# A change to a kernel

A Trainium2 kernel in raw Bass. Each change is traced through the code before it is run; then its result is given, and at the end why.

## The inputs

From the reference program:

~~~python
D_MODEL = 1024
BATCH = 1
SEQ = 256
DEPTH = 1
N_HEADS = 8
QK_NOPE_DIM = 64
QK_ROPE_DIM = 32
V_HEAD_DIM = 64
Q_LORA_RANK = 384
KV_LORA_RANK = 256
ROPE_BASE = 10000.0
Q_BLOCK = 128
QK_DIM = QK_NOPE_DIM + QK_ROPE_DIM
ATTN_WIDTH = N_HEADS * V_HEAD_DIM
CONV_CHANNELS = 512
CONV_KERNEL = 31
N_GROUPS = 4
EXPERTS_PER_GROUP = 8
TOP_K_IN_GROUP = 2
D_EXPERT = 128
EPS = 1e-6
SPLIT_POINTS = tuple(int(v) for v in np.cumsum([Q_LORA_RANK, KV_LORA_RANK, QK_ROPE_DIM, 2 * CONV_CHANNELS]))
IN_COLS = Q_LORA_RANK + KV_LORA_RANK + QK_ROPE_DIM + 2 * CONV_CHANNELS + 2 * D_MODEL
DEPTH_2 = 2
CHUNK = 64
N_MIXERS = 2
GDN_QK_HEADS = 8
GDN_V_HEADS = 16
GDN_HEAD_DIM = 128
GDN_QK_WIDTH = GDN_QK_HEADS * GDN_HEAD_DIM
GDN_V_WIDTH = GDN_V_HEADS * GDN_HEAD_DIM
GDN_CONV_CH = 2 * GDN_QK_WIDTH + GDN_V_WIDTH
GDN_IN_WIDTH = GDN_CONV_CH + GDN_V_WIDTH + 2 * GDN_V_HEADS
CONV_WIDTH = 4
FOX_HEADS = 16
FOX_HEAD_DIM = 64
FOX_WIDTH = FOX_HEADS * FOX_HEAD_DIM
def setup_inputs(seed=0):
    out = dict(first_inputs(seed))
    for name, value in second_inputs(seed + 1).items():
        if name != "x":
            out[name + "_2"] = value
    return out
def setup_inputs(seed=0):
    import zlib
    import numpy as np
    out = dict(_drawn_inputs(seed))
    spreads = {}
    factors = {'ada_b': 3.096,
     'norm1_g': 8.0,
     'norm2_g': 5.966,
     'q_norm_g': 8.0,
     'kv_norm_g': 8.0,
     'conv_b': 8.0,
     'conv_ln_g': 8.0,
     'conv_ln_b': 8.0,
     'router_group_b': 8.0,
     'router_expert_b': 8.0,
     'final_norm_g': 2.706,
     'ada_b_2': 3.192,
     'a_norm_w_2': 3.118,
     'b_qn_w_2': 8.0,
     'b_kn_w_2': 8.0,
     'b_f_bias_2': 27.64}
    for name, (base, spread) in spreads.items():
        noise = np.random.default_rng([zlib.crc32(name.encode()), seed]).standard_normal(out[name].shape)
        drawn = base * np.exp(spread * noise) if base else spread * noise
        out[name] = __import__('jax').numpy.asarray(drawn.astype(out[name].dtype))
    for name, factor in factors.items():
        out[name] = (out[name] * factor).astype(out[name].dtype)
    return out
~~~

## The kernel

This version passes the check below. Parts that the changes do not touch are left out, as marked.

~~~python
from contextlib import ExitStack
import numpy as np
import concourse.bass as bass
from concourse import mybir
F32 = mybir.dt.float32
F32R = mybir.dt.float32r
I32 = mybir.dt.int32
ALU = mybir.AluOpType
ACT = mybir.ActivationFunctionType
AXX = mybir.AxisListType.X
T = 256
# ... lines 12 to 21 stand in the diff
BLOCKS = ("eye", "big", "m0", "m1", "m2", "m3", "m4", "m5", "m0T")
CIDX = {n: i * 128 for i, n in enumerate(CONSTS)}
# ... lines 24 to 43 left out
def chunks():
    out = []
    def add(name, src, rows, *cols):
        out.append((name, src, rows, cols))
    def ada(a, b):
# ... lines 49 to 55 left out
    def halves(name, src, c0, c1, rows=D, n=256):
        for x, c in (("a", c0), ("b", c1)):
            add(name + x, src, (0, rows), (c, c + n))
# ... lines 59 to 73 left out
    for n, src, rows, c in (("wo", "w_o_attn", 512, 0), ("wco", "w_conv_out", 512, 0), ("wout0", "w_out", D, 0), ("wout1", "w_out", D, 512)):
# ... lines 75 to 77 left out
        if n == "wout1":
            ada(7, 9)
        add(n + "a", src, (0, rows), (c, c + w))
        add(n + "b", src, (0, rows), (c + w, c + 2 * w))
    ada(9, 10)
# ... lines 83 to 90 stand in the diff
                add(f"ada{j}" + "ab"[x], "ada_w", part[0], (512 * j, 512 * j + 512))
            else:
                add(f"ada2_{j // 6 - 2}_{j % 6}" + "ab"[x], f"ada_w_2.{j // 6 - 2}", *part)
# ... lines 94 to 116 left out
    return out
def sizes():
# ... lines 119 to 125 stand in the diff
        at += 128 * n
    return out, at
class Sig:
# ... lines 129 to 132 left out
    def up(self, key):
        self.done += 1
        assert self.place[key] == self.done, (key, self.done)
        return self.sem
    def at(self, key):
# ... lines 138 to 141 left out
    def wait_ge(self, sig, key):
        v = sig.at(key)
        if self.past.get(sig.sem.name, 0) < v:
            self.past[sig.sem.name] = v
            self.e.wait_ge(sig.sem, v)
# ... lines 147 to 153 left out
    for _ in gen:
# ... lines 155 to 160 left out
    for _ in main:
# ... lines 162 to 180 left out
                break
ORDER = [c[0] for c in chunks()]
# ... lines 183 to 195 stand in the diff
    return out
SPOT = ring_spots()
def before(n):
    lo, hi = SPOT[ORDER[n]]
    if ORDER[n][:2] == "ov":
        out = [f"ov{int(ORDER[n][2:]) - 4}"] if int(ORDER[n][2:]) > 3 else []
    else:
        out = [m for m in ORDER[n % NLOAD:n:NLOAD] if m[:2] != "ov"][-1:]
    for m in range(n - 1, max(-1, n - 40), -1):
        a, b = SPOT[ORDER[m]]
        if a < hi and lo < b:
# ... lines 207 to 213 stand in the diff
for _name, _k in (("g_mx", 1), ("g_d", 4), ("g_e", 4), ("g_s", 1), ("g_v", 1), ("g_oh", 4), ("g_ix", 4), ("g_mi", 1), ("pr", 32),
                  ("es", 8), ("e_mx", 1), ("e_d", 8), ("e_e", 8), ("e_s", 1), ("e_r", 1), ("pp", 8), ("v1", 1), ("o1", 8),
# ... lines 216 to 230 left out
G4, H2, K8 = range(4), range(2), range(8)
def build_program(nc, ins, out):
    ctx = ExitStack()
    with ctx:
        def sb(name, shape, dt=F32):
            return ctx.enter_context(nc.sbuf_tensor(name, shape, dt))
        def sig(name, events, by=1):
            return Sig(ctx.enter_context(nc.semaphore(name)), list(events), by)
# ... lines 239 to 249 left out
        tmpb = sb("tmpb", [128, 512])
# ... lines 251 to 257 stand in the diff
        xH2 = sb("xH2", [128, 8, T], F32R)
        xL2 = sb("xL2", [128, 8, T], F32R)
        wH2 = sb("wH2", [128, 2, 2048], F32R)
        wL2 = sb("wL2", [128, 2, 2048], F32R)
        with ExitStack() as part:
            def sb1(name, shape, dt=F32):
                return part.enter_context(nc.sbuf_tensor(name, shape, dt))
            A = sb1("arena", [128, 17408])
            St = sb1("St", [128, 4, 4, 128])
            vnw = sb1("vnw", [128, 2, 4, 128])
            Ein = sb1("Ein", [128, 4, 2, 128])
# ... lines 269 to 285 stand in the diff
            return cst[0:p, CIDX[name]:CIDX[name] + n]
# ... lines 287 to 290 left out
        def halves(a):
            return a.rearrange("p (q n) -> p q n", q=2)
        def fours(a):
            return a.rearrange("p (i n) -> p i n", i=4)
        def raw(name, kt=1):
            return ring[:, SPOT[name][0]:SPOT[name][1]].rearrange("p (k n) -> p k n", k=kt)
# ... lines 297 to 305 left out
        gat = A[:, 10872:14968].rearrange("p (k t) -> p k t", k=16)
        oT1 = A[:, 14968:15992].rearrange("p (k t) -> p k t", k=4)
        m1k = A[:, 0:512].rearrange("p (k t) -> p k t", k=2)
        yc = A[:, 3584:5632].rearrange("p (k t) -> p k t", k=8)
# ... lines 310 to 327 left out
        rowi = small[:, 600:608].bitcast(I32)
# ... lines 329 to 355 left out
        fx, fm, cum = s3(0), s3(1), s3(2)
        ncT = small[0:16, 320:576]
# ... lines 358 to 373 left out
        def loaded(name):
            if name[:2] == "ov":
                return l_over[int(name[2:]) % 4]
            return l_slot[ORDER.index(name) % NLOAD]
# ... lines 378 to 383 left out
        ada_acc = sig("ada_acc", [(j, k) for j in range(2, 24) for k in K8])
# ... lines 385 to 388 left out
        mod_d = sig("mod_d", [(u, i) for u in G4 for i in range((4, 2, 3, 2)[u])])
# ... lines 390 to 396 stand in the diff
        def lo_of(name, q):
            return lo_d if by_dve(name, q) else lo_p
# ... lines 399 to 414 left out
        at_qk, at_t, at_pv = sig("at_qk", K8), sig("at_t", K8), sig("at_pv", K8)
        at_max = sig("at_max", [(h, n) for h in K8 for n in range(3)])
        at_nrm = sig("at_nrm", [(h, n) for h in K8 for n in range(3)])
# ... lines 418 to 444 stand in the diff
        pj_t = sig("pj_t", [(*t, i) for t in TILES if t[1] != "z" for i in range(3)])
# ... lines 446 to 473 left out
        cs_a = sig("cs_a", [(g, q, n) for g in G4 for q in H2 for n in range(3)])
        PG = [("ao", g) for g in G4] + [("bo", g) for g in H2]
# ... lines 476 to 482 stand in the diff
        fp_h = sig("fp_h", [(g, n) for g in G4 for n in ("q", "z")])
# ... lines 484 to 490 left out
        def routed(name):
            at, k = ROUTE[name]
            a = small[:, at:at + 2 * k]
# ... lines 494 to 504 stand in the diff
                return lat_p, x
# ... lines 506 to 514 left out
        def freed_by(name):
            if name[:3] == "ada":
                j = int(name[3:-1]) if name[3] != "2" or name[4] != "_" else 12 + 6 * int(name[5]) + int(name[7])
# ... lines 518 to 530 stand in the diff
                while self.n < 4 * SPLIT.index(name) + 4:
                    self.go()
# ... lines 533 to 539 stand in the diff
                split.need(base + "a")
                for _ in range(4):
# ... lines 542 to 555 left out
        def tensor_program(e):
            pe = e.e
            freed = {b: () for b in range(8)}
            def bank(b):
                for s, key in freed[b]:
                    e.wait_ge(s, key)
                return banks[b]
            def until(b, *events):
                freed[b] = events
            def mm(o, l, r, start=True, stop=True):
                return pe.matmul(o, l, r, start=start, stop=stop, skip_group_check=True)
# ... lines 567 to 577 left out
            def parts(name, kt):
                i = SPLIT.index(name) % 2
                return (wH2[:, i, :].rearrange("p (k n) -> p k n", k=kt), wL2[:, i, :].rearrange("p (k n) -> p k n", k=kt))
            cols = []
# ... lines 582 to 609 left out
            def ada(j):
# ... lines 611 to 627 left out
            def linear3(base, u, done, keys, use, free, first=False):
                if first:
                    wh, wl = parts(base + "a", 8)
# ... lines 631 to 643 left out
                for j in range(2 if first else 0, 4):
                    name = base + "ab"[j // 2]
                    wh, wl = parts(name, 8)
# ... lines 647 to 657 left out
            def conv_in(x, n, ks):
                name = f"cv{x}" + "ab"[n]
                wh, wl = parts(name, 4)
# ... lines 661 to 793 left out
            def tiles4(base, at, src, ready):
                for x in range(2):
                    w = raw(base + "ab"[x], 4)
                    e.wait_ge(loaded(base + "ab"[x]), base + "ab"[x])
                    for j in range(4):
# ... lines 799 to 801 left out
                        for k in range(4):
                            for s, key in ready:
                                e.wait_ge(s, key)
                            i = mm(p[:, 256 * (j % 2):256 * (j % 2) + 256], w[:, k, 128 * j:128 * j + 128], src[:, k, :], k == 0, k == 3)
                        i.then_inc(wo_p.up(at + t))
# ... lines 807 to 809 left out
            def w_out():
                for t in range(8):
                    name = f"wout{t // 4}" + "ab"[t // 2 % 2]
                    w = raw(name, 8)
                    e.wait_ge(loaded(name), name)
# ... lines 815 to 823 stand in the diff
                        stat(1, t - 4, 6)
# ... lines 825 to 828 left out
            def route():
                w = raw("rt", 8)
                e.wait_ge(loaded("rt"), "rt")
# ... lines 832 to 854 left out
                mm(p[:, 8:12], C("ones"), oh[:, 1, :], False, True).then_inc(rt_p.up("rank"))
# ... lines 856 to 861 left out
            def gather():
                for k in range(8):
                    p = bank(3 + k % 4)
                    e.wait_ge(pick_d, (3, 1))
                    e.wait_ge(hk_d, (k // 4, 1))
# ... lines 867 to 878 stand in the diff
                e.wait_ge(pick_d, (4, 1))
# ... lines 880 to 882 left out
                i.then_inc(pick_p.up("w"))
                until(7, (rt_d, "ws"))
            def turn_pick(i):
# ... lines 886 to 890 left out
                m.then_inc(pick_p.up(i))
                until(7, (pick_a, i))
# ... lines 893 to 904 stand in the diff
                p = bank(2)
                e.wait_ge(hid_d, u)
# ... lines 907 to 918 stand in the diff
            def scatter(t, i):
# ... lines 920 to 922 left out
                e.wait_ge(pick_a, t // 2)
# ... lines 924 to 929 left out
            def decays():
                w = raw("ba", 8)
                e.wait_ge(loaded("ba"), "ba")
# ... lines 933 to 1148 left out
            def out_proj(name, g, u, last=False):
# ... lines 1150 to 1152 left out
                for n in range(8):
                    wn = f"{name}{g}" + "ab"[n // 4]
                    wh, wl = parts(wn, 4)
# ... lines 1156 to 1170 left out
            def forgets():
                w = raw("ff", 8)
                e.wait_ge(loaded("ff"), "ff")
                p = bank(3)
                for q in range(2):
# ... lines 1176 to 1198 stand in the diff
                wh, wl = parts(name, 8)
                for q in range(2):
                    p = bank(q)
                    r = slice(128 * q, 128 * q + 128)
                    for k in range(8):
                        e.wait_ge(lo_of(name, k // 2), (name, k // 2))
# ... lines 1205 to 1211 left out
                wh, wl = parts(name, 8)
# ... lines 1213 to 1223 left out
            def fox_project(g):
# ... lines 1225 to 1228 left out
                for i in range(2):
# ... lines 1230 to 1233 left out
                    if i == 0:
                        mm(p[:, :], C("blk1"), fsq[g % 2][:, 0:512]).then_inc(fp_p.up((g, "s0")))
                    else:
                        mm(p[:, :], C("blk1"), fsq[g % 2][:, 512:1024]).then_inc(fp_p.up((g, "s1")))
# ... lines 1238 to 1240 left out
            def fox_head(h):
                g, i, n = h // 4, h % 4, h % 2
                X = fqk[g % 2]
# ... lines 1244 to 1250 stand in the diff
                e.wait_ge(fp_h, (g, "q"))
# ... lines 1252 to 1306 left out
            weave(tiles4("wo", 0, oT1, [(at_o, 7)]), (gln, 1), (gad, 0.5))
            each(gln)
            weave(tiles4("wco", 8, cacc, [(cn_a, ("s", 3))]), (gad, 1))
# ... lines 1310 to 1316 left out
            for u in range(42):
# ... lines 1318 to 1325 left out
                if 1 <= u < 41:
# ... lines 1327 to 1333 stand in the diff
            warm(1, 5)
# ... lines 1335 to 1369 left out
        def scalar_program(e):
            act = e.e
            def fn(o, a, func, scale=1.0, bias=0.0):
                return act.activation(o, a, func, scale=scale, bias=bias)
            def cp(o, a, scale=1.0):
                return act.activation(o, a, ACT.Copy, scale=scale)
            def high():
# ... lines 1377 to 1385 stand in the diff
                        cp(wH2[:, n % 2, c], raw(name)[:, 0, c]).then_inc(hi_a.up((name, q)))
# ... lines 1387 to 1398 left out
            def root(u, b):
                e.wait_ge(stat_p, (u, 7))
                fn(rstd[:, 0, :], banks[b][:, 0:256], ACT.Ln, 1.0 / D, epsc).then_inc(root_a.up((u, 0)))
# ... lines 1402 to 1512 left out
            def high_tokens():
                for h in range(2):
                    for q in range(2):
                        e.wait_ge(hk_p, h)
                        cp(hkH[:, q, 512 * h:512 * h + 512], banks[3 + 2 * h + q][:, :]).then_inc(hk_a.up((h, q)))
            def gather():
                e.wait_ge(rt_d, "gd")
                fn(routed("g_e"), routed("g_d"), ACT.Exp).then_inc(xg_a.up("g"))
# ... lines 1521 to 1532 stand in the diff
                cp(flat(pickT[:, 2 * i:2 * i + n, :]), banks[7][:, 0:256 * n]).then_inc(pick_a.up(i))
            def silu_up(u):
                e.wait_ge(up_p, u)
                if u >= 2:
                    e.wait_ge(hid_d, u - 2)
                fn(silu[:, u % 2, :], banks[u % 2][:, 0:128], ACT.Silu).then_inc(sil_a.up(u))
            def turn_hid(u):
                e.wait_ge(tr_p, u)
                if u >= 2:
                    e.wait_ge(dn_p, u - 2)
                cp(hidT[:, u % 2, :], banks[2][:, 0:128]).then_inc(ht_a.up(u))
            def high_y(t):
                e.wait_ge(dn_p, 8 * t + 7)
# ... lines 1546 to 1754 left out
            def high_fox(g):
                for q in range(2):
                    e.wait_ge(fh_o, 8 * g + 4 * q + 3)
                    e.wait_ge(op_p, ("bo", g - 1, 7) if g else ("ao", 3, 7))
# ... lines 1759 to 1772 stand in the diff
                split.need(name)
# ... lines 1774 to 1869 left out
            fn(gat[:, :, :], gat[:, :, :], ACT.Sigmoid).then_inc(gate_a.up(0))
# ... lines 1871 to 1875 left out
            for k in range(8):
# ... lines 1877 to 1886 stand in the diff
                    gather_over(u - 8)
# ... lines 1888 to 1897 left out
            fn(rstd[:, 1, :], rstd[:, 1, :], ACT.Ln, 1.0 / D, epsc).then_inc(root_a.up((2, 2)))
            e.wait_ge(root_a, (2, 2))
            fn(rstd[:, 1, :], rstd[:, 1, :], ACT.Exp, -0.5).then_inc(root_a.up((2, 3)))
# ... lines 1901 to 1936 left out
        def vector_program(e):
# ... lines 1938 to 1940 left out
            def stt(o, a, s, b, op0, op1):
                return dve.scalar_tensor_tensor(o, a, s, b, op0, op1)
            def ts(o, a, s1, op0, s2=None, op1=None):
                return dve.tensor_scalar(o, a, s1, s2, op0) if op1 is None else dve.tensor_scalar(o, a, s1, s2, op0, op1)
            def cp(o, a):
                return dve.tensor_copy(o, a)
            def red(o, a, op):
                return dve.tensor_reduce(o, a, AXX, op)
            def minus(o, x, h):
                return tt(o, x, h.bitcast(F32), ALU.subtract)
# ... lines 1951 to 1965 left out
            def ada(j):
# ... lines 1967 to 2156 left out
            def gated(at):
                for t in range(8):
                    yield
                    if t % 2:
                        e.wait_ge(gate_a, 0)
                        e.wait_ge(wo_p, at + t)
                        p = banks[(t // 2) % 4]
                        for j in (t - 1, t):
                            g = gat[:, at + j, :]
                            tt(g, p[:, 256 * (j % 2):256 * (j % 2) + 256], g, ALU.mult).then_inc(wo_d.up(at + j))
            def add_x(u, n, p, gate, at=None):
                at = 256 * (n % 2) if at is None else at
                stt(xT[:, n, :], p[:, at:at + 256], adaT[:, gate + n:gate + n + 1], xT[:, n, :],
                    ALU.mult, ALU.add).then_inc(x_d.up((u, n)))
            def w_out():
# ... lines 2172 to 2178 stand in the diff
            def low_tokens(h):
                for q in range(2):
                    e.wait_ge(hk_a, (h, q))
                    c = slice(512 * h, 512 * h + 512)
                    minus(hkL[:, q, c], banks[3 + 2 * h + q][:, :], hkH[:, q, c]).then_inc(hk_d.up((h, q)))
            def route():
# ... lines 2185 to 2273 left out
                after("rows")
# ... lines 2275 to 2280 stand in the diff
            def gated_up(u):
# ... lines 2282 to 2285 left out
                stt(hid[:, u % 2, :], silu[:, u % 2, :], wsl[:, u:u + 1], banks[u % 2][:, 128:256], ALU.mult, ALU.mult).then_inc(hid_d.up(u))
            def low_y(t):
                for j in range(2):
# ... lines 2289 to 2291 left out
                    minus(ysL[:, 512 * j:512 * j + 512], banks[3 + 2 * (t % 2) + j][:, :], ysH[:, 512 * j:512 * j + 512]).then_inc(y_d.up((t, j)))
# ... lines 2293 to 2506 left out
            def out_proj(name, g, u, gate, last=False):
                for n in range(8):
# ... lines 2509 to 2516 left out
                    else:
                        e.wait_ge(*((oa_d, (name, g - 1, n)) if g else (x_d, ("s" if u == 3 else u - 1, n))))
                        stt(xT[:, n, :], banks[n % 2][:, 0:256], adaT[:, gate + n:gate + n + 1], xT[:, n, :],
                            ALU.mult, ALU.add).then_inc(oa_d.up((name, g, n)))
# ... lines 2521 to 2537 stand in the diff
                name = f"fvz{g}a"
                split.need(name)
# ... lines 2540 to 2651 left out
            e.wait_ge(norm_h, (0, 7))
            e.wait_ge(at_o, 7)
            for k in range(8):
                stt(hT[:, k, :], xT[:, k, :], modA[:, k:k + 1], rstd[:, 0, :], ALU.mult, ALU.mult).then_inc(norm_d.up((1, k, "y")))
# ... lines 2656 to 2669 stand in the diff
                if 2 <= u and (u - 2) % 8 == 7:
# ... lines 2671 to 2728 left out
        def gpsimd_program(e):
            pool = e.e
            def minus(o, x, h):
                return pool.tensor_tensor(o, x, h.bitcast(F32), ALU.subtract)
# ... lines 2733 to 2741 left out
            def normed(u, shift):
                for k in range(8):
                    e.wait_ge(norm_d, (u, 7 if u else k, "l"))
                    pool.tensor_scalar(hT[:, k, :], hT[:, k, :], shift(k), None, ALU.add).then_inc(norm_h.up((u, k)))
# ... lines 2746 to 2754 left out
            def load_over(j):
                name = f"ov{j}"
# ... lines 2757 to 2762 stand in the diff
            last = [None]
            def finish():
                t, last[0] = last[0], None
                if t:
# ... lines 2767 to 2770 left out
                    if n == "z":
                        if g >= 2:
                            e.wait_ge(cs_d, (g - 2, "o1"))
                        elif g == 1:
                            e.wait_ge(ada_col, 23)
                        else:
                            e.wait_ge(dec_p, 0)
# ... lines 2778 to 2808 left out
            def back(g):
                def faded(c):
                    at = 32 * (c % 2) + 16 * (c // 2) + 4 * g
# ... lines 2812 to 2877 left out
            for x in range(2):
                if x:
                    split.need("cv1b")
                for k in range(4 * x, 4 * x + 4):
                    e.wait_ge(norm_d, (0, k, "l"))
                    pool.tensor_scalar(hT[:, k, :], hT[:, k, :], adaT[:, k:k + 1], None, ALU.add).then_inc(norm_h.up((0, k)))
# ... lines 2884 to 2890 left out
            each(gx_)
# ... lines 2892 to 2901 stand in the diff
            e.wait_ge(dn_p, 39)
# ... lines 2903 to 2931 left out
        def sync_program(e):
            sp = e.e
            def load(n):
                name = ORDER[n]
                if name[:2] == "ov":
                    return
                off, k = PLACE[name]
                for m in before(n):
                    for s, key in freed_by(m):
                        e.wait_ge(s, key)
                if SPOT[name][1] > FIRST and name not in EARLY:
# ... lines 2943 to 2950 stand in the diff
            sp.dma_start(vec[:, :], ins["vec"]).then_inc(l_vec.up(0), 16)
# ... lines 2952 to 2954 left out
            sp.dma_start(cst[:, 0:256], ins["cst"][:, 0:256]).then_inc(l_cst.up(0), 16)
            sp.dma_start(xT[:, :, :], ins["xT"]).then_inc(l_x.up(0), 16)
            for n in range(3, len(ORDER)):
                load(n)
                if ORDER[n] == "gt0b":
                    sp.dma_start(cst[:, 256:NCONST], ins["cst"][:, 256:NCONST]).then_inc(l_cst2.up(0), 16)
# ... lines 2961 to 2966 left out
        def _(e):
            sync_program(Lane(e))
        @block.tensor
        def _(e):
            tensor_program(Lane(e))
        @block.scalar
        def _(e):
            scalar_program(Lane(e))
        @block.vector
        def _(e):
            vector_program(Lane(e))
        @block.gpsimd
        def _(e):
# ... lines 2980 to 3015 left out
def layout(inputs):
    a = {k: np.asarray(v) for k, v in inputs.items()}
    def cols(x):
# ... lines 3019 to 3048 left out
    exw = np.empty((32, 128, 3072), np.float32)
    for i in range(32):
        g, e = divmod(i, 8)
        up = np.concatenate([tiled(a["expert_w_gate"][0, g, e]), tiled(a["expert_w_up"][0, g, e])], 2)
# ... lines 3053 to 3060 left out
def kernel(**inputs):
# ... lines 3062 to 3065 left out
    ins = {n: nc.dram_tensor(f"in_{n}", x.shape, mybir.dt.from_np(x.dtype), kind="ExternalInput").ap()
# ... lines 3067 to 3072 left out
~~~

## The check

Each version is built for the chip and then run in the instruction-level simulator with its race detector on. The run must end, and the outputs must be finite and agree with the reference within bounds. A version can fail by a data race, a semaphore race, a deadlock, NaN or inf, wrong values, a read of memory that it has not written, or a refusal by the build. The simulator fills memory that was never written with NaN and refuses most reads of bytes that still belong to an earlier tile.

## Change 1, to the kernel above

~~~diff
--- before.py
+++ after.py
@@ -12,10 +12,11 @@
 D = 1024
 EPS = 1e-6
 RING = 20480
-LONG = 26624
+LONG = 28672
+OVER = 37888
 FIRST = 8192
 LATE = 6144
-NLOAD = 8
+NLOAD = 12
 BIG = 1.0e30
 NEG = -3.0e38
 CONSTS = ("ident", "ones", "blkU", "blk1", "triU", "sel0", "sel1", "fox", "perm", "iota")
@@ -83,8 +84,12 @@
     add("rt", "router", (0, D), (0, 36))
     h = 0
     for u in range(40):
-        add(f"ex{u}" if u < 32 else f"ov{u - 32}", "expert", None, (0, 3072))
-        while h < 28 and 10 * h <= 7 * u + 10:
+        if u < 32:
+            add(f"ex{u}", "expert", None, (0, 2048))
+            add(f"dn{u}", "expert", None, (2048, 3072))
+        else:
+            add(f"ov{u - 32}", "expert", None, (0, 3072))
+        while u and h < 28 and 8 * h <= 7 * u + 1:
             j, x = 10 + h // 2, h % 2
             part = (512 * x, 512 * x + 512), (512 * (j % 6), 512 * (j % 6) + 512)
             if j < 12:
@@ -119,7 +124,7 @@
     at, out = 0, {}
     for name, source, rows, cols in chunks():
         if source == "expert":
-            out[name] = (0, 3072)
+            out[name] = (0, cols[0][1] - cols[0][0])
             continue
         n = sum(b - a for a, b in cols) * ((rows[1] - rows[0]) // 128 if rows else 1)
         out[name] = (at, n)
@@ -183,13 +188,23 @@
 PLACE, _TOTAL = sizes()
 WIDE = ORDER[ORDER.index("woa"):ORDER.index("gqk0a")]
 EARLY = ("ada3a", "ada1a", "ada3b", "rt")
-SPLIT = [n for n in ORDER if PLACE[n][1] == 2048 and n[:3] != "ada" and n[0] not in "uw"]
+SPLIT = [n for n in ORDER if n[:2] == "ov" or PLACE[n][1] == 2048 and n[:3] != "ada" and n[0] not in "uw"]
+def expert_spots():
+    four = (0, 3072, RING, RING + 3072)
+    out = {f"ex{u}": four[u % 4] for u in range(32)}
+    out.update((f"dn{u}", four[u % 4] + 2048) for u in range(32))
+    out.update((f"ov{j}", (LONG, LONG + 3072, LONG + 6144, *four, LONG)[j]) for j in range(8))
+    for n in ORDER[ORDER.index("rt"):ORDER.index("ov0")]:
+        if n[:3] == "ada":
+            out[n] = 6144 if n[-1] == "a" else RING + 6144
+    return {**out, "gqk0a": 0, "gqk0b": 6144, "ba": 2048}
+EXPERTS = expert_spots()
 def ring_spots():
     out, at = {}, 0
     for name in ORDER:
         k = PLACE[name][1]
-        at = {"ada3a": RING, "wob": 0, "ada4a": FIRST, "wout0a": 6144, "wout0b": 0, "ada7a": FIRST, "wout1a": 2048, "ada9a": 16384, "rt": RING + 1024, "ex0": 0, "ada1b": 4096, "ov6": LONG - 3072, "ada2_1_5b": 10240, "ov7": RING}.get(name, at)
-        if at + k > (LONG if name in EARLY or "ex4" in out and name in WIDE else RING if name in WIDE else FIRST if "gt3b" not in out else LATE):
+        at = {"ada3a": RING, "wob": 0, "ada4a": FIRST, "wout0a": 6144, "wout0b": 0, "ada7a": FIRST, "wout1a": 2048, "ada9a": 16384, "rt": RING + 1024, "ada1b": 4096, **EXPERTS}.get(name, at)
+        if name not in EXPERTS and at + k > (LONG if name in EARLY else RING if name in WIDE else FIRST if "gt3b" not in out else LATE):
             at = 0
         out[name] = (at, at + k)
         at += k
@@ -207,7 +222,9 @@
             out.append(ORDER[m])
     return out
 def by_dve(name, q):
-    if name[:2] in ("cv", "in") or name[0] in "ab":
+    if name[:2] == "ex":
+        return q == 3 and name != "ex0"
+    if name[:2] in ("cv", "in", "ov") or name[0] in "ab":
         return q % 2 == 1
     return q == 3 and (name[0] == "f" or name[:4] == "gqk0")
 ROUTE, _n = {}, 72
@@ -251,7 +268,7 @@
         tmpc = sb("tmpc", [128, 512])
         sqn = sb("sqn", [128, 512])
         with ExitStack() as part:
-            ring = part.enter_context(nc.sbuf_tensor("ring", [128, LONG], F32))
+            ring = part.enter_context(nc.sbuf_tensor("ring", [128, OVER], F32))
         sb("ring_start", [128, LATE])
         ogH = sb("ogH", [128, 4, T], F32R)
         ogL = sb("ogL", [128, 4, T], F32R)
@@ -269,17 +286,16 @@
             sz = sb1("sz", [128, 4, 256])
         with ExitStack() as part:
             sb1("ring_end", [128, LONG - RING])
-            xg = sb1("xg", [128, 8, 640])
+            xg = sb1("xg", [128, 8, 512])
             hkH = sb1("hkH", [128, 2, D], F32R)
             hkL = sb1("hkL", [128, 2, D], F32R)
             pick = sb1("pick", [128, 2, 640], F32R)
             pickT = sb1("pickT", [128, 5, T], F32R)
             ysH = sb1("ysH", [128, D], F32R)
             ysL = sb1("ysL", [128, D], F32R)
-            silu = sb1("silu", [128, 2, 128])
-            hid = sb1("hid", [128, 2, 128])
-            hidT = sb1("hidT", [128, 2, 128])
             wsl = sb1("wsl", [128, 40])
+        silu, hid = ((tmpb[:, 256 * i:256 * i + 256]).rearrange("p (n t) -> p n t", n=2) for i in range(2))
+        hidT = tmpc[:, 0:256].rearrange("p (n t) -> p n t", n=2)
         accs = [sz[:, 2 * i:2 * i + 2, :].rearrange("p i n -> p (i n)") for i in range(2)]
         banks = [ctx.enter_context(nc.psum_tensor(f"bank{i}", [128, 512], F32)) for i in range(8)]
         def C(name, p=128, n=128):
@@ -390,7 +406,7 @@
         r2_d = sig("r2_d", ["g", 0, 1, 2])
         norm_d = sig("norm_d", [(u, k, n) for u in G4 for k, n in ([(k, "y") for k in K8] if u == 1 else AHEAD if u else sum(HALVES, []))] + [(4, k, "y") for k in K8])
         norm_a = sig("norm_a", [(u, k) for u in G4 for k in K8])
-        norm_h = sig("norm_h", [(u, k) for u in (0, 2, 3) for k in K8])
+        norm_h = sig("norm_h", [(u, k) for u in range(4) for k in K8])
         hi_a = sig("hi_a", [(n, q) for n in SPLIT for q in G4])
         lo_d = sig("lo_d", [(n, q) for n in SPLIT for q in G4 if by_dve(n, q)])
         lo_p = sig("lo_p", [(n, q) for n in SPLIT for q in G4 if not by_dve(n, q)])
@@ -418,27 +434,26 @@
         at_exp = sig("at_exp", [(h, n) for h in K8 for n in H2])
         at_pt, at_o = sig("at_pt", K8), sig("at_o", K8)
         gate_a = sig("gate_a", [0])
-        wo_p, wo_d = sig("wo_p", range(16)), sig("wo_d", range(16))
-        yc_h = sig("yc_h", K8)
+        wo_p, wo_d = sig("wo_p", range(24)), sig("wo_d", range(16))
         cn_p = sig("cn_p", range(2))
         cn_d = sig("cn_d", [("c", n) for n in G4] + [("n", n) for n in G4])
         cn_a = sig("cn_a", [("q", n) for n in G4] + ["ln", "e"] + [("s", n) for n in G4])
-        wu_p = sig("wu_p", K8)
         x_d = sig("x_d", [(u, k) for u in (1, 2, "s", 3, 4) for k in K8])
         oa_d = sig("oa_d", [(n, g, k) for n, g in (("ao", 0), ("ao", 1), ("ao", 2), ("bo", 0)) for k in K8])
         U40 = range(40)
         hk_p = sig("hk_p", H2)
-        hk_a, hk_d = (sig(n, [(h, q) for h in H2 for q in H2]) for n in ("hk_a", "hk_d"))
+        hk_a = sig("hk_a", [(h, q) for h in H2 for q in H2])
+        hk_d = sig("hk_d", [(h, q) for h in H2 for q in H2] + [("g", t, h) for t in range(5) for h in H2])
         rt_p, rt_d = sig("rt_p", ["lg", "rank"]), sig("rt_d", STEPS)
         pick_d = sig("pick_d", [(t, q) for t in range(5) for q in H2])
         pick_p, pick_a = sig("pick_p", ["w", 0, 1, 2, "o0", "o1"]), sig("pick_a", [0, 1, 2, "o0", "o1"])
-        xg_p, xg_a = sig("xg_p", K8), sig("xg_a", ["g", 0, 1, 2, 3, 4, 5, "e", 6, 7])
+        xg_p, xg_a = sig("xg_p", K8), sig("xg_a", ["g", 0, 1, 2, 3, (0, 0), 4, 5, "e", 6, 7, (0, 1)] + [(t, h) for t in range(1, 5) for h in H2])
         up_p, sil_a, hid_d, tr_p, ht_a, dn_p = (sig(n, U40) for n in ("up_p", "sil_a", "hid_d", "tr_p", "ht_a", "dn_p"))
         y_a, y_d = (sig(n, [(t, j) for t in range(5) for j in H2]) for n in ("y_a", "y_d"))
         sc_p = sig("sc_p", [(t, i) for t in range(5) for i in G4])
         xt_d = sig("xt_d", [(t, n) for t in G4 for n in K8])
-        dec_p = sig("dec_p", range(3))
-        dec_d, dec_a = sig("dec_d", range(10)), sig("dec_a", range(7))
+        dec_p = sig("dec_p", range(6))
+        dec_d, dec_a = sig("dec_d", range(14)), sig("dec_a", range(10))
         pj_p = sig("pj_p", TILES)
         pj_a = sig("pj_a", TILES)
         pj_s = sig("pj_s", [(*t, i) for t in TILES for i in range(3)])
@@ -476,7 +491,6 @@
         op_a = sig("op_a", [(*p, q) for p in PG for q in H2])
         op_h = sig("op_h", [(*p, q) for p in PG for q in H2])
         op_p = sig("op_p", [(*p, n) for p in PG for n in K8])
-        fg_p, fg_d, fg_a = sig("fg_p", range(3)), sig("fg_d", range(4)), sig("fg_a", range(3))
         fp_p = sig("fp_p", [(g, n) for g in G4 for n in (0, 1, 2, 3, "v0", "v1", "s0", "s1", "z")])
         fp_a = sig("fp_a", [(g, n) for g in G4 for n in (1, 3, "q0", "l0", "e0", "q1", "l1", "e1", "z", "z1", "z2", "z3")])
         fp_d = sig("fp_d", [(g, n) for g in G4 for n in (0, 2, "v0", "v1", "n0", "n1")])
@@ -494,11 +508,10 @@
             return a if k == 1 else halves(a)
         def ada_name(j):
             return f"ada{j}" if j < 12 else f"ada2_{j // 6 - 2}_{j % 6}"
-        def under_split():
-            names = [n for n in WIDE if SPOT[n][0] < RING and 12288 < SPOT[n][1]]
-            return [freed_by([n for n in names if (n[:3] == "ada") == x][-1])[0] for x in (False, True)]
         def used(name):
             x = 2 * (name[-1] == "b") + 1
+            if name[:2] in ("ex", "ov"):
+                return up_p, int(name[2:]) + 32 * (name[0] == "o")
             if name[:2] == "cv":
                 return cv_p, (int(name[2]), x // 2)
             if name[:2] == "in":
@@ -518,13 +531,15 @@
                 if j < 2:
                     return [(ada_pe, (j, name[-1]))]
                 return [(ada_acc, (j, 7 if name[-1] == "b" else 3))]
+            if name[:2] == "ov":
+                return [(dn_p, 32 + int(name[2:]))]
+            if name[:2] == "dn":
+                return [(dn_p, int(name[2:]))]
             if name in SPLIT:
                 return [(lo_of(name, q), (name, q)) for q in range(4)]
-            if name[:2] in ("ex", "ov"):
-                return [(dn_p, int(name[2:]) + 32 * (name[0] == "o"))]
             x = 4 * (name[-1] == "b") + 3
             return [{"in1": (lat_p, 4), "uq": (qkv_p, ("q", 3)), "ukv": (qkv_p, ("v", 1)), "rt": (rt_p, "lg"), "ba": (dec_p, 0),
-                     "ff": (fg_p, 0), "wo": (wo_p, x), "wco": (wo_p, 8 + x), "wout0": (wu_p, x // 2), "wout1": (wu_p, 4 + x // 2)}
+                     "ff": (dec_p, 3), "wo": (wo_p, x), "wco": (wo_p, 8 + x), "wout0": (wo_p, 16 + x // 2), "wout1": (wo_p, 20 + x // 2)}
                     [name[:-1] if name[0] == "w" else name]]
         class Split(Steps):
             def need(self, name):
@@ -533,7 +548,7 @@
             def ahead(self, name, n):
                 i = SPLIT.index(name) + 1
                 for _ in range(n):
-                    if i < len(SPLIT) and self.n < 4 * i + 4 and SPLIT[i][:4] != "gqk0":
+                    if i < len(SPLIT) and self.n < 4 * i + 4 and SPLIT[i][:2] not in ("ex", "ov") and SPLIT[i][:4] != "gqk0":
                         self.go()
         def beside(split, base, sink, first=False):
             if first:
@@ -815,9 +830,9 @@
                     b = (t // 2) % 4
                     p = bank(b) if t % 2 == 0 else banks[b]
                     for k in range(8):
-                        e.wait_ge(yc_h, k)
+                        e.wait_ge(norm_h, (1, k))
                         i = mm(p[:, 256 * (t % 2):256 * (t % 2) + 256], w[:, k, 128 * (t % 2):128 * (t % 2) + 128], yc[:, k, :], k == 0, k == 7)
-                    i.then_inc(wu_p.up(t))
+                    i.then_inc(wo_p.up(16 + t))
                     if t % 2:
                         until(b, (x_d, (1, t)))
                     elif t >= 4:
@@ -867,12 +882,12 @@
                     gathered(p[:, :], k, 0, 512).then_inc(xg_p.up(k))
                     until(3 + k % 4, (xg_a, k))
             def gather_over(i):
-                p = bank(7)
+                p = bank(2)
                 e.wait_ge(pick_d, (4, 1))
                 for k in range(4):
                     m = gathered(p[:, 128 * k:128 * k + 128], 4 * i + k, 512, 640)
                 m.then_inc(pick_p.up(f"o{i}"))
-                until(7, (pick_a, f"o{i}"))
+                until(2, (pick_a, f"o{i}"))
             def weigh():
                 p = bank(7)
                 e.wait_ge(rt_d, "wf")
@@ -893,12 +908,16 @@
             def expert(u):
                 return f"ex{u}" if u < 32 else f"ov{u - 32}"
             def up(u):
-                t, w = u // 8, raw(expert(u))
-                p = bank(u % 2)
-                e.wait_ge(loaded(expert(u)), expert(u))
+                t, name = u // 8, expert(u)
+                wh, wl = parts(name, 8)
+                p = bank(u % 2)[:, 0:256]
+                c = slice(128 * (t % 2), 128 * (t % 2) + 128)
                 for k in range(8):
-                    e.wait_ge(*((xg_a, k) if t < 4 else (pick_a, "o1")))
-                    i = mm(p[:, 0:256], xg[:, k, 128 * t:128 * t + 128], w[:, 0, 256 * k:256 * k + 256], k == 0, k == 7)
+                    e.wait_ge(lo_of(name, k // 2), (name, k // 2))
+                    e.wait_ge(hk_d, ("g", t, k // 4))
+                    mm(p, xH2[:, k, c], wh[:, k, :], k == 0, False)
+                    mm(p, xH2[:, k, c], wl[:, k, :], False, False)
+                    i = mm(p, xL2[:, k, c], wh[:, k, :], False, k == 7)
                 i.then_inc(up_p.up(u))
                 until(u % 2, (hid_d, u))
             def turn_hid(u):
@@ -907,12 +926,14 @@
                 tr(p[:, 0:128], hid[:, u % 2, :]).then_inc(tr_p.up(u))
                 until(2, (ht_a, u))
             def down(u):
-                t, w = u // 8, raw(expert(u))
+                t, name = u // 8, f"dn{u}" if u < 32 else f"ov{u - 32}"
+                w = raw(name)[:, 0, -1024:]
+                e.wait_ge(loaded(name), name)
                 e.wait_ge(ht_a, u)
                 for j in range(2):
                     b = 3 + 2 * (t % 2) + j
                     p = bank(b) if u % 8 == 0 else banks[b]
-                    i = mm(p[:, :], hidT[:, u % 2, :], w[:, 0, 2048 + 512 * j:2560 + 512 * j], u % 8 == 0, u % 8 == 7)
+                    i = mm(p[:, :], hidT[:, u % 2, :], w[:, 512 * j:512 * j + 512], u % 8 == 0, u % 8 == 7)
                     if u % 8 == 7:
                         until(b, (y_d, (t, j)))
                 i.then_inc(dn_p.up(u))
@@ -1176,23 +1197,23 @@
                     for k in range(8):
                         e.wait_ge(norm_h, (3, k))
                         i = mm(p[:, 16 * q:16 * q + 16], hT[:, k, 128 * q:128 * q + 128], w[:, k, :], k == 0, k == 7)
-                i.then_inc(fg_p.up(0))
-                until(3, (fg_d, 0))
+                i.then_inc(dec_p.up(3))
+                until(3, (dec_d, 10))
                 yield
                 yield
                 p = bank(4)
-                e.wait_ge(fg_d, 2)
+                e.wait_ge(dec_d, 12)
                 mm(p[:, 0:16], C("triU"), fx[:, 0, :])
                 mm(p[:, 16:32], C("triU"), fx[:, 1, :], True, False)
-                mm(p[:, 16:32], C("ones"), fx[:, 0, :], False, True).then_inc(fg_p.up(1))
-                until(4, (fg_d, 3))
+                mm(p[:, 16:32], C("ones"), fx[:, 0, :], False, True).then_inc(dec_p.up(4))
+                until(4, (dec_d, 13))
                 yield
                 p = bank(5)
-                e.wait_ge(fg_d, 3)
+                e.wait_ge(dec_d, 13)
                 for q in range(2):
                     i = tr(p[0:16, 128 * q:128 * q + 128], cum[:, q, :])
-                i.then_inc(fg_p.up(2))
-                until(5, (fg_a, 2))
+                i.then_inc(dec_p.up(5))
+                until(5, (dec_a, 9))
                 yield
             def fox_vz(g):
                 name = f"fvz{g}a"
@@ -1244,7 +1265,7 @@
                 r0 = 64 * (i % 2)
                 qt, kt = X[r0:r0 + 64, i // 2, :], X[r0:r0 + 64, 2 + i // 2, :]
                 p = bank(3)
-                e.wait_ge(fg_a, 2)
+                e.wait_ge(dec_a, 9)
                 mm(p[:, 0:256], C("ident", 16, 128)[:, h:h + 1].broadcast_to([16, 128]), ncT).then_inc(fh_p[0].up(h))
                 until(3, (fh_c, (h, 2)))
                 p = bank(4)
@@ -1327,7 +1348,7 @@
                     turn_hid(u - 1)
                 if 2 <= u:
                     down(u - 2)
-                for _ in range((u + 1) * 7 // 5 - u * 7 // 5):
+                for _ in range((u + 1) * 7 // 4 - u * 7 // 4):
                     next(gad, None)
                 if 11 <= u and (u - 11) % 8 < 4:
                     scatter((u - 11) // 8, (u - 11) % 8)
@@ -1377,9 +1398,8 @@
                 for n, name in enumerate(SPLIT):
                     for q in range(4):
                         e.wait_ge(loaded(name), name)
-                        if name[:4] == "gqk0":
-                            for s, key in under_split():
-                                e.wait_ge(s, key)
+                        if name == "ex0":
+                            e.wait_ge(ada_acc, (9, 7))
                         if n >= 2:
                             e.wait_ge(*used(SPLIT[n - 2]))
                         c = slice(512 * q, 512 * q + 512)
@@ -1521,12 +1541,24 @@
                 for k in range(8):
                     e.wait_ge(xg_p, k)
                     cp(xg[:, k, 0:512], banks[3 + k % 4][:, :]).then_inc(xg_a.up(k))
+                    if k == 3:
+                        group(0, 0)
                     if k == 5:
                         e.wait_ge(rt_d, "ed")
                         fn(routed("e_e"), routed("e_d"), ACT.Exp).then_inc(xg_a.up("e"))
             def gather_over(i):
                 e.wait_ge(pick_p, f"o{i}")
-                cp(xg[:, 4 * i:4 * i + 4, 512:640], fours(banks[7][:, :])).then_inc(pick_a.up(f"o{i}"))
+                e.wait_ge(hk_d, ("g", 0, 1))
+                cp(xg[:, 4 * i:4 * i + 4, 0:128], fours(banks[2][:, :])).then_inc(pick_a.up(f"o{i}"))
+            def group(t, h):
+                if t >= 2:
+                    e.wait_ge(up_p, 8 * t - 9)
+                if t == 4:
+                    e.wait_ge(pick_a, "o1")
+                else:
+                    e.wait_ge(xg_a, 4 * h + 3)
+                s, c = slice(4 * h, 4 * h + 4), 128 * (t % 4)
+                cp(xH2[:, s, 128 * (t % 2):128 * (t % 2) + 128], xg[:, s, c:c + 128]).then_inc(xg_a.up((t, h)))
             def turn_pick(i):
                 e.wait_ge(pick_p, i)
                 n = 2 if i < 2 else 1
@@ -1759,14 +1791,14 @@
                     cp(ogH[:, 2 * q:2 * q + 2, :], fo[:, 4 * g + 2 * q:4 * g + 2 * q + 2, :]).then_inc(op_a.up(("bo", g, q)))
             def forgets():
                 yield
-                e.wait_ge(fg_d, 1)
-                fn(fm, fm, ACT.Exp).then_inc(fg_a.up(0))
-                e.wait_ge(fg_a, 0)
-                fn(fm, fm, ACT.Ln, 1.0, 1.0).then_inc(fg_a.up(1))
-                yield
-                yield
-                e.wait_ge(fg_p, 2)
-                fn(ncT, banks[5][0:16, 0:256], ACT.Copy, -1.0).then_inc(fg_a.up(2))
+                e.wait_ge(dec_d, 11)
+                fn(fm, fm, ACT.Exp).then_inc(dec_a.up(7))
+                e.wait_ge(dec_a, 7)
+                fn(fm, fm, ACT.Ln, 1.0, 1.0).then_inc(dec_a.up(8))
+                yield
+                yield
+                e.wait_ge(dec_p, 5)
+                fn(ncT, banks[5][0:16, 0:256], ACT.Copy, -1.0).then_inc(dec_a.up(9))
                 yield
             def fox_vz(g):
                 name = f"fvz{g}a"
@@ -1877,10 +1909,17 @@
                 e.wait_ge(norm_d, (1, k, "y"))
                 fn(hT[:, k, :], hT[:, k, :], ACT.Identity, bias=adaT[:, 24 + k:25 + k]).then_inc(norm_a.up((1, k)))
             high_tokens()
+            split.need("ex0")
             gather()
+            group(0, 1)
+            split.need("ex1")
             for u in range(42):
                 if u < 40:
                     silu_up(u)
+                if u < 38:
+                    split.need(f"ex{u + 2}" if u < 30 else f"ov{u - 30}")
+                if u % 8 in (2, 3) and u < 32:
+                    group(u // 8 + 1, u % 8 - 2)
                 if 2 <= u < 5:
                     turn_pick(u - 2)
                 if 8 <= u < 10:
@@ -2172,7 +2211,7 @@
                 for t in range(8):
                     yield
                     if t % 2:
-                        e.wait_ge(wu_p, t)
+                        e.wait_ge(wo_p, 16 + t)
                         e.wait_ge(ada_out, 5)
                         add_x(1, t - 1, banks[(t // 2) % 4], 16)
                         add_x(1, t, banks[(t // 2) % 4], 16)
@@ -2275,6 +2314,11 @@
                 ts(v["row"][:, 0, :], rows, v["og"][:, 1:2], ALU.add).then_inc(rt_d.up("row"))
                 after("row")
                 cp(rowi, v["row"][:, 0, :]).then_inc(rt_d.up("rowi"))
+            def group(t, h):
+                e.wait_ge(xg_a, (t, h))
+                s, c = slice(4 * h, 4 * h + 4), 128 * (t % 4)
+                w = slice(128 * (t % 2), 128 * (t % 2) + 128)
+                minus(xL2[:, s, w], xg[:, s, c:c + 128], xH2[:, s, w]).then_inc(hk_d.up(("g", t, h)))
             def weigh():
                 e.wait_ge(pick_p, "w")
                 cp(wsl[:, :], banks[7][:, 0:40]).then_inc(rt_d.up("ws"))
@@ -2521,17 +2565,17 @@
                     yield
             def forgets():
                 yield
-                e.wait_ge(fg_p, 0)
+                e.wait_ge(dec_p, 3)
                 e.wait_ge(op_p, ("ao", 3, 7))
                 tt(fx, halves(banks[3][:, 0:32]), row[:, RIDX["b_f_bias_2"]:RIDX["b_f_bias_2"] + 16].rearrange("p (o n) -> p o n", o=1)
-                   .broadcast_to([128, 2, 16]), ALU.add).then_inc(fg_d.up(0))
-                e.wait_ge(fg_d, 0)
-                stt(fm, fx, -1.0, fx, ALU.mult, ALU.min).then_inc(fg_d.up(1))
-                e.wait_ge(fg_a, 1)
-                stt(fx, fx, 0.0, fm, ALU.min, ALU.subtract).then_inc(fg_d.up(2))
-                yield
-                e.wait_ge(fg_p, 1)
-                cp(cum, halves(banks[4][:, 0:32])).then_inc(fg_d.up(3))
+                   .broadcast_to([128, 2, 16]), ALU.add).then_inc(dec_d.up(10))
+                e.wait_ge(dec_d, 10)
+                stt(fm, fx, -1.0, fx, ALU.mult, ALU.min).then_inc(dec_d.up(11))
+                e.wait_ge(dec_a, 8)
+                stt(fx, fx, 0.0, fm, ALU.min, ALU.subtract).then_inc(dec_d.up(12))
+                yield
+                e.wait_ge(dec_p, 4)
+                cp(cum, halves(banks[4][:, 0:32])).then_inc(dec_d.up(13))
                 yield
                 yield
             def fox_vz(g):
@@ -2656,14 +2700,21 @@
             low_tokens(0)
             route()
             gad = chain(*[ada(j) for j in range(10, 24)])
+            group(0, 0)
+            group(0, 1)
+            split.need("ex1")
             for u in range(42):
                 if u == 1:
                     weigh()
                     gated_up(0)
                 if 1 <= u < 40:
                     gated_up(u)
-                for _ in range((u + 1) * 7 // 5 - u * 7 // 5):
+                for _ in range((u + 1) * 7 // 4 - u * 7 // 4):
                     next(gad, None)
+                if u < 38:
+                    split.need(f"ex{u + 2}" if u < 30 else f"ov{u - 30}")
+                if u % 8 in (2, 3) and u < 32:
+                    group(u // 8 + 1, u % 8 - 2)
                 if u == 30:
                     tt(gain2[:, :], vcol("final_norm_g", 0, 8), vcol("final_norm_g", 0, 8), ALU.mult).then_inc(r2_d.up("g"))
                     modulation(2, 56, 15, vcol("norm_w_2", 0, 8), vcol("final_norm_g", 0, 8))
@@ -2757,6 +2808,10 @@
                 for m in before(ORDER.index(name)):
                     for s, key in freed_by(m):
                         e.wait_ge(s, key)
+                if j < 3:
+                    e.wait_ge(xg_a, (4, 1))
+                    e.wait_ge(hk_d, ("g", 4, 1))
+                    e.wait_ge(pick_p, "o1")
                 pool.indirect_dma_start(raw(name)[:, 0, :], None, ins["exw"], bass.IndirectOffsetOnAxis(ap=rowi[:, j:j + 1], axis=0),
                                         bounds_check=4095, oob_is_err=False
                                         ).then_inc(loaded(name).up(name), 16)
@@ -2892,10 +2947,15 @@
             for j in range(8):
                 e.wait_ge(wo_d, 8 + j)
                 e.wait_ge(cn_d, ("n", 3))
-                pool.tensor_tensor(yc[:, j, :], gat[:, j, :], gat[:, 8 + j, :], ALU.add).then_inc(yc_h.up(j))
-            e.wait_ge(rt_d, "rowi")
-            for j in range(8):
-                load_over(j)
+                pool.tensor_tensor(yc[:, j, :], gat[:, j, :], gat[:, 8 + j, :], ALU.add).then_inc(norm_h.up((1, j)))
+            for u in range(40):
+                split.need(f"ex{u}" if u < 32 else f"ov{u - 32}")
+                e.wait_ge(rt_d, "rowi")
+                if u == 28:
+                    for j in range(3):
+                        load_over(j)
+                if 31 <= u < 36:
+                    load_over(u - 28)
             split.need("gqk0b")
             normed(2, lambda k: adaT[:, 48 + k:49 + k])
             each(project(0))
@@ -2943,8 +3003,9 @@
                     e.wait_ge(gt_p, 15)
                 if SPOT[name][1] > RING and name not in EARLY:
                     e.wait_ge(stat_p, (1, 7))
-                if name[:2] == "ex":
-                    source = ins["exw"][128 * int(name[2:]):128 * int(name[2:]) + 128, :]
+                if name[:2] in ("ex", "dn"):
+                    u, c = int(name[2:]), slice(0, 2048) if name[0] == "e" else slice(2048, 3072)
+                    source = ins["exw"][128 * u:128 * u + 128, c]
                 else:
                     source = ins["wts"][off:off + 128 * k].rearrange("(p n) -> p n", n=k)
                 sp.dma_start(ring[:, SPOT[name][0]:SPOT[name][1]], source).then_inc(loaded(name).up(name), 16)
~~~

### Trace

1. The diff, hunk by hunk.
 - Constants: `LONG` 28672, new `OVER` 37888, `NLOAD` 12.
 - `chunks`: each `ex` becomes `ex` (2048) plus `dn` (1024); `ov` stays 3072; the `ada` interleave is repaced.
 - `sizes`, `SPLIT`, `expert_spots`, `ring_spots`: `ex` and `ov` join the split stream and get fixed ring places.
 - `by_dve`: `ov` odd quarters go to Vector, even ones to gpsimd.
 - Buffers: `ring` grows to 37888 words; `xg` narrows to 512; `silu`, `hid` and `hidT` move into `tmpb` and `tmpc`.
 - Semaphores: `yc_h` joins `norm_h`, `wu_p` joins `wo_p`, and `fg_*` join `dec_*`. `hk_d` and `xg_a` gain group events.
 - `used` and `freed_by` get expert entries.
 - Tensor: `up` uses three split matmuls, `down` reads `dn`, and `gather_over` moves to bank 2.
 - Scalar, Vector, gpsimd: `group` is added, `need` calls enter the 42-trip loop, and `load_over` moves into a gpsimd loop of 40 trips.
 - Sync: separate `ex` and `dn` sources.

2. Ring layout. `ring_start` takes 0..6144, `ogH` and `ogL` 6144..8192, `xH2` 8192..10240, `xL2` 10240..12288, `wH2` 12288..16384, and `wL2` 16384..20480 = `RING`. The places `four` are 0, 3072, 20480 and 23552, each 3072 long. The `ada` chunks lie at 6144 and 26624, each 2048 long, so they end at 8192 and 28672. No expert chunk lies on `wH2` or `wL2`. Do older `ada4`..`ada9` chunks under 8192..20480 still hold live bytes when `ex0` is split? `if name == "ex0": e.wait_ge(ada_acc, (9, 7))` covers them on ScalarE, and the low parts follow `hi_a`. Closed for those.

3. The upper overlay. `ring_end` runs to 28672, `xg` to 32768, `hkH` to 34816, `hkL` to 36864, and `pick` to 38144. `ov0`..`ov2` cover 28672..37888. Are these buffers dead by then? `load_over` for `j < 3` waits `xg_a (4,1)`, `hk_d ("g",4,1)` and `pick_p "o1"`. Those are the last reads of `xg`, and the gathers from `hkH`, `hkL` and `pick`. Matmuls complete in program order, as the Trainium skill's TensorE page states, so `o1` covers the earlier gathers. Closed.

4. `xg_a` order. ScalarE `gather` raises "g", 0, 1, 2, 3, then `group(0,0)` raises (0,0), then 4, 5, "e", 6, 7, and afterwards (0,1). This equals the declared list. Groups 1 to 4 follow at trips 2,3; 10,11; 18,19; 26,27. `group(2)` waits `up_p` 7, `group(3)` 15 and `group(4)` 23, each the last reader of the `xH2` half being replaced. `gather_over` writes `xg` columns 0:128 only after `hk_d ("g",0,1)`. Closed.

5. Split slots in the static part. At trip 0, ScalarE does `silu_up(0)` and then splits `ex2`, which waits `used(ex0)` = `up_p` 0, already met. At trip 15 `ex17` waits `up_p` 15. Loading `ex17` at place 1 needs the low parts of `ex13`; `dn17` needs `dn_p` 13, raised at tensor trip 15. Closed.

6. `ada` pacing. The last chunk, h = 27, enters at u = 31, since 216 <= 218 there and 216 > 211 at u = 30. Steps through trip 31 number 32*7//4 = 56, which is 14 blocks of four if the omitted `ada` has four steps. The body of `ada` is left out, as are other users of `tmpb` and `tmpc`, so whether those collide with `silu`, `hid` and `hidT` stays open.

7. The gpsimd loop, first trips. `split.need("ex0")` runs the low quarters of `ex0`, then `rowi` is awaited. Trip 28 finishes `ex28` and issues `ov0`..`ov2`. They need `group(4,1)`, done at ScalarE and Vector trip 27; that trip needs `ex29` high parts, which need `up_p` 27, and the low parts of `ex27` are done. Closed.

8. Trip 31: `need("ex31")`, then `load_over(3)`. `ov3` at 0..3072 overlaps `ex28` and `dn28`; it waits `dn_p` 28, issued by tensor trip 30. Trip 30 needs only `ex30`, whose low parts exist. Closed.

9. Trip 32: `need("ov0")`, then `load_over(4)`. What does that wait for? `before` starts with `out = [f"ov{int(ORDER[n][2:]) - 4}"] if int(ORDER[n][2:]) > 3 else []`, which for `ov4` is `ov0`. The new `freed_by` gives `return [(dn_p, 32 + int(name[2:]))]`, so gpsimd waits on `dn_p` 32, the completion of `down(32)`.

10. When does `down(32)` issue? The tensor loop has `if 2 <= u: down(u - 2)`, so trip 34. The call of `up` sits in omitted lines, but `down(32)` also needs `ht_a` 32, and the pipeline fixed by `turn_hid(u - 1)` and `down(u - 2)` places `up(u)` in trip u. ScalarE's `if u < 40: silu_up(u)` follows the same numbering. Thus `up(33)` precedes `down(32)` on the tensor queue.

11. Can `up(33)` finish? It has `e.wait_ge(lo_of(name, k // 2), (name, k // 2))` with name `ov1`. `by_dve` returns `q % 2 == 1` for `ov`, so quarters 0 and 2 are `lo_p`, made by gpsimd. gpsimd reaches `need("ov1")` only at trip 33, after `load_over(4)` of trip 32. Could they be made early? `need` stops at `while self.n < 4 * SPLIT.index(name) + 4`, which for `ov0` ends before any step of `ov1`, and the printed loop calls no `ahead`.

12. The cycle: gpsimd is held at `dn_p` 32 before the `ov4` DMA; the tensor engine is held in `up(33)` at `lo_p ("ov1", 0)`; that increment lies behind gpsimd's wait. `dn_p` comes only from the tensor engine, which has reached at most `down(30)` or `down(31)`. Does `Lane` skip the wait? It skips only values already awaited; trip 31 awaited 28 at most from the printed overlaps, and 32 is larger. Nothing breaks the cycle.

13. Remaining places. `norm_h` now has u = 1 raised by gpsimd between u = 0 and u = 2, in declared order. `dec_p` 3..5, `dec_d` 10..13 and `dec_a` 7..9 replace the `fg` events one for one. `gather_over` on bank 2 is guarded by `bank(2)` and `until(2, (pick_a, ...))`. These close on the printed lines.

14. Weighing: the cycle in steps 9 to 12 does not depend on timing; it arises whenever gpsimd reaches trip 32. The uncertain `tmpb`/`tmpc` sharing rests on omitted lines and ranks lower. The forecast is a hang in the overflow part of the expert loop, with `load_over(4)` waiting for a `down` that needs later gpsimd work.

Verdict before the run: it deadlocks (chance of passing: 5 in 100).

### Result

The version deadlocked.

~~~text
DeadlockException: Deadlock detected!
simulate(): machine quiescent with 40 timeline(s) still parked — deadlock:
  core 0 I-12144: parked on SemWait { wait: SyncWait { sync_type: semaphore, id: 190, ant_name: Some("sil_a"), wait_mode: sem_ge_imm, wait_value: Some(34), wait_reg: None }, receive_overhead_ns: 11 }
  core 0 I-13844: parked on SemWait { wait: SyncWait { sync_type: semaphore, id: 194, ant_name: Some("dn_p"), wait_mode: sem_ge_imm, wait_value: Some(33), wait_reg: None }, receive_overhead_ns: 8 }
  core 0 I-3416: parked on SemWait { wait: SyncWait { sync_type: semaphore, id: 142, ant_name: Some("lo_p"), wait_mode: sem_ge_imm, wait_value: Some(144), wait_reg: None }, receive_overhead_ns: 29 }
~~~

## Trying a fix

Steps 9 to 12 found it: `dn_p` 33 is gpsimd in `load_over(4)` awaiting `down(32)`; the `lo_p` wait fits `up(33)`, and `sil_a` 34 is Vector awaiting its `silu`. Each reload must follow the low parts that the awaited `down` needs, hence trips 34 to 37.

~~~diff
--- before.py
+++ after.py
@@ -2955,6 +2955,6 @@
                     for j in range(3):
                         load_over(j)
-                if 31 <= u < 36:
-                    load_over(u - 28)
+                if u == 31 or 34 <= u < 38:
+                    load_over(3 if u == 31 else u - 30)
             split.need("gqk0b")
             normed(2, lambda k: adaT[:, 48 + k:49 + k])
~~~

`ov4` to `ov7` wait for `down(32)` to `down(35)`, which stand behind `up(34)` to `up(37)`. The low parts for these are made before each load, and each chunk is still loaded two trips before its own `need`. `ov3` keeps trip 31. The remaining risk is a second fault after the experts: `ov5` to `ov7` lie where `arena` begins, and some waits before its first writes are left out. That keeps the chance moderate. Chance of passing: 66 in 100.

The patched version passed the check.

The run confirms that moving the four reloads ends the deadlock; the patched version was not run on a chip. It cures the fault. The code places the loads of `ov4` to `ov7` at trips 34 to 37 instead of 32 to 35, and their waits are unchanged: they already had to wait for `down(32)` to `down(35)`, the first of which stands in tensor trip 34. Of `ov5` to `ov7` only `ov5` starts where `arena` begins, at 20480; `ov6` starts at 23552 and `ov7` at 28672, further inside it. That `up(u)` stands in trip `u`, and that `sil_a` is Vector's wait, rest on left-out lines.

## Why change 1 failed

The rule comes from the code: gpsimd makes its `lo_p` increments in program order, so it must not wait on work that needs a later one. Before the change, gpsimd issued all eight overflow loads in a row and could wait on `dn_p`, because `up` read the raw chunk and needed no low parts from gpsimd. The waits are hardware semaphores, so a chip would hang too; the Trainium skill's "Debugging Trainium Hangs" lists unsatisfiable semaphore waits as a cause.

The trace in hindsight. Steps 9 to 12 decided it, and they hold. Step 10 inferred the place of `up`, whose call is left out, from the printed pipeline; the parked waits fit it. Step 6 left open whether `silu`, `hid` and `hidT` in `tmpb` and `tmpc` collide with other users. The deadlock does not settle that, but the patched version keeps those lines and passes, so the simulator accepts them. Step 11 also rested on the left-out `go` of `Steps`, since `need` itself is printed whole, and the parked `lo_p` wait bears it out.

To carry over. When an engine that issues loads also takes over part of the split for the same stream, check each wait before a load: waiting for an earlier chunk's last consumer can need split work queued later on that very engine. Place the load behind that work, or wait for less where only the earlier DMA must have landed.
